# A change to a kernel

A Trainium2 kernel in Tile. Each change is traced through the code before it is run; then its result is given, and at the end why.

## The inputs

From the reference program:

~~~python
D_MODEL = 1024
BATCH = 1
SEQ = 512
DEPTH = 2
N_MIXERS = 2
S5_GROUP = 16
S5_GROUPS = D_MODEL // S5_GROUP
S5_STATE = 64
N_HEADS = 16
HEAD_DIM = D_MODEL // N_HEADS
IDX_HEADS = 8
IDX_DIM = 64
TOPK_MAX = 256
Q_BLOCK = 128
ROPE_THETA = 10000.0
D_FF = ((8 * D_MODEL // 3 + 255) // 256) * 256
N_S5 = (DEPTH + 1) // 2
N_DSA = DEPTH // 2
DSA_PROJ = 3 * D_MODEL + IDX_HEADS * IDX_DIM + IDX_DIM + IDX_HEADS
EPS = 1e-6
kernel_name = 'hybrid_s5_dsa_swiglu_trunk'
_drawn_inputs = setup_inputs
def setup_inputs(seed: int = 0) -> dict:
    key = jax.random.key(seed)
    ks = jax.random.split(key, 20)
    f32 = jnp.float32
    nrm = lambda k, shape, s: jax.random.normal(k, shape, f32) * s
    x = jax.random.normal(ks[0], (BATCH, SEQ, D_MODEL), f32)
    n_idx = jnp.arange(S5_STATE, dtype=f32)
    s5_lambda_re = -0.5 + nrm(ks[1], (N_S5, S5_GROUPS, S5_STATE), 0.01)
    s5_lambda_im = math.pi * n_idx[None, None, :] + nrm(ks[2], (N_S5, S5_GROUPS, S5_STATE), 0.01)
    s5_log_dt = jax.random.uniform(ks[3], (N_S5, S5_GROUPS), f32, math.log(1e-3), math.log(1e-1))
    s5_b_re = nrm(ks[4], (N_S5, S5_GROUPS, S5_STATE, S5_GROUP), (2 * S5_GROUP) ** -0.5)
    s5_b_im = nrm(ks[5], (N_S5, S5_GROUPS, S5_STATE, S5_GROUP), (2 * S5_GROUP) ** -0.5)
    s5_c_re = nrm(ks[6], (N_S5, S5_GROUPS, S5_GROUP, S5_STATE), (2 * S5_STATE) ** -0.5)
    s5_c_im = nrm(ks[7], (N_S5, S5_GROUPS, S5_GROUP, S5_STATE), (2 * S5_STATE) ** -0.5)
    s5_d = nrm(ks[8], (N_S5, D_MODEL), 1.0)
    s5_w_glu = nrm(ks[9], (N_S5, D_MODEL, 2 * D_MODEL), D_MODEL ** -0.5)
    dsa_w_in = nrm(ks[10], (N_DSA, D_MODEL, DSA_PROJ), D_MODEL ** -0.5)
    dsa_q_norm = 1.0 + nrm(ks[11], (N_DSA, HEAD_DIM), 0.02)
    dsa_k_norm = 1.0 + nrm(ks[12], (N_DSA, HEAD_DIM), 0.02)
    dsa_w_o = nrm(ks[13], (N_DSA, D_MODEL, D_MODEL), D_MODEL ** -0.5)
    ffn_w_gate_up = nrm(ks[14], (DEPTH, D_MODEL, 2 * D_FF), D_MODEL ** -0.5)
    ffn_w_down = nrm(ks[15], (DEPTH, D_FF, D_MODEL), D_FF ** -0.5)
    norm_mix = 1.0 + nrm(ks[16], (DEPTH, D_MODEL), 0.02)
    norm_ffn = 1.0 + nrm(ks[17], (DEPTH, D_MODEL), 0.02)
    return {'x': x, 's5_lambda_re': s5_lambda_re, 's5_lambda_im': s5_lambda_im, 's5_log_dt': s5_log_dt,
            's5_b_re': s5_b_re, 's5_b_im': s5_b_im, 's5_c_re': s5_c_re, 's5_c_im': s5_c_im,
            's5_d': s5_d, 's5_w_glu': s5_w_glu, 'dsa_w_in': dsa_w_in, 'dsa_q_norm': dsa_q_norm,
            'dsa_k_norm': dsa_k_norm, 'dsa_w_o': dsa_w_o, 'ffn_w_gate_up': ffn_w_gate_up,
            'ffn_w_down': ffn_w_down, 'norm_mix': norm_mix, 'norm_ffn': norm_ffn}
def setup_inputs(seed=0):
    import zlib
    import numpy as np
    out = dict(_drawn_inputs(seed))
    spreads = {}
    factors = {'s5_lambda_re': 8.0, 'dsa_q_norm': 8.0, 'dsa_k_norm': 8.0, 'norm_mix': 2.902}
    for name, (base, spread) in spreads.items():
        noise = np.random.default_rng([zlib.crc32(name.encode()), seed]).standard_normal(out[name].shape)
        drawn = base * np.exp(spread * noise) if base else spread * noise
        out[name] = jnp.asarray(drawn.astype(out[name].dtype))
    for name, factor in factors.items():
        out[name] = (out[name] * factor).astype(out[name].dtype)
    return out
~~~

## The kernel

This version passes the check below. Parts that the changes do not touch are left out, as marked.

~~~python
from contextlib import ExitStack
from functools import partial
import numpy as np
import concourse.bass as bass
import concourse.tile as tile
from concourse import mybir
from concourse.masks import make_identity
from concourse._compat import with_exitstack
F32 = mybir.dt.float32
F32R = mybir.dt.float32r
BF16 = mybir.dt.bfloat16
I32 = mybir.dt.int32
AF = mybir.ActivationFunctionType
ALU = mybir.AluOpType
AX = mybir.AxisListType
PSUM = bass.MemoryType.PSUM
P = 128
D = 1024
S = 512
KT = D // P
FF = 2816
FT = FF // P
EPS = 1e-6
TB = S // P
G = 64
H16 = 16
SP = 64
GP = G // 2
T8 = 8
NCH = S // T8
UN = 8
UGP = GP // UN
GLU_BLOCKS = (0, 5, 3, 2, 2, 2, 1, 1)
PIECES = ((0, 0, 0), (0, 3, 2), (0, 4, 2), (0, 4, 2), (1, 4, 3), (2, 4, 4), (1, 3, 2), (1, 3, 3))
VADD = (1, 2, 3, 4, 5, 6, 7)
WADD = ()
WSUB = ()
GLO = True
MACT = True
ROUND = 12582912.0
LOG2E = 1.4426950408889634
LN2_HI = 0.693359375
LN2_LO = -2.12194440e-4
EXPC = (1.9875691500e-4, 1.3981999507e-3, 8.3334519073e-3, 4.1665795894e-2, 1.6666665459e-1, 5.0000001201e-1)
TWO_PI = 0.6366197723675814
PIO2 = (1.5703125, 4.837512969970703125e-4, 7.549789948768648e-8)
SINC = (-1.9515295891e-4, 8.3321608736e-3, -1.6666654611e-1)
COSC = (2.443315711809948e-5, -1.388731625493765e-3, 4.166664568298827e-2)
NH = 16
HD = 64
IH = 8
TOPK = 128
FILL = -1.0e30
GONE = -3.0e38
NEG = 2.0**100
AHEAD = 2
NA = 15
NB = 4
def rope_consts():
    inv = (10000.0 ** (-np.arange(0, HD, 2) / HD)).astype(np.float32)
    ang = np.arange(S, dtype=np.float32)[:, None] * inv[None, :]
    cos = np.cos(ang).astype(np.float32)
    sin = np.sin(ang).astype(np.float32)
    return np.concatenate([cos, cos, -sin, sin], axis=1)
def braid(*steps):
    out, live = [None] * len(steps), list(enumerate(steps))
    while live:
        for it in list(live):
            try:
                next(it[1])
            except StopIteration as e:
                out[it[0]] = e.value
                live.remove(it)
    return out
class Small:
    def __init__(self, eng, pool, shape, tag):
        self.eng, self.pool, self.shape, self.tag, self.n = eng, pool, list(shape), tag, 0
    def new(self, dt=F32):
        self.n += 1
        return self.pool.tile(self.shape, dt, name=f"{self.tag}{self.n}")
    def tt(self, a, b, op, out=None):
        out = self.new() if out is None else out
        self.eng.tensor_tensor(out, a, b, op=op)
        return out
    def mul(self, a, b, out=None):
        return self.tt(a, b, ALU.mult, out)
    def add(self, a, b, out=None):
        return self.tt(a, b, ALU.add, out)
    def sub(self, a, b, out=None):
        return self.tt(a, b, ALU.subtract, out)
    def ts(self, a, s1, s2, op0, op1=None, out=None):
        out = self.new() if out is None else out
        if op1 is None:
            self.eng.tensor_scalar(out, a, s1, None, op0=op0)
        else:
            self.eng.tensor_scalar(out, a, s1, s2, op0=op0, op1=op1)
        return out
    def stt(self, a, s, b, op0, op1, out=None):
        out = self.new() if out is None else out
        self.eng.scalar_tensor_tensor(out, a, s, b, op0=op0, op1=op1)
        return out
    def exp_steps(self, x):
        x = self.ts(x, -87.0, 88.0, ALU.max, ALU.min)
        yield
        n = self.ts(x, LOG2E, ROUND, ALU.mult, ALU.add)
# ... lines 106 to 120 left out
    def exp(self, x):
        return braid(self.exp_steps(x))[0]
    def cos_sin_steps(self, th, out):
        ks, sq = (self.pool.tile([P, 2] + self.shape[1:], F32, name=n) for n in ("ks", "sq"))
# ... lines 125 to 172 left out
        a, b = (self.pool.tile([P, 2] + self.shape[1:], F32, name=f"cs{i}") for i in range(2))
# ... lines 174 to 178 left out
class Trunk:
    def __init__(self, tc, ctx):
        self.tc, self.nc = tc, tc.nc
        nc = tc.nc
        self.cp = ctx.enter_context(tc.tile_pool(name="const", bufs=1))
        self.xp = ctx.enter_context(tc.tile_pool(name="xp", bufs=1))
        self.hp = ctx.enter_context(tc.tile_pool(name="hp", bufs=1))
        self.wp = ctx.enter_context(tc.tile_pool(name="wp", bufs=3))
        self.ap = ctx.enter_context(tc.tile_pool(name="ap", bufs=1))
        self.tp = ctx.enter_context(tc.tile_pool(name="tp", bufs=2))
        self.pp = ctx.enter_context(tc.tile_pool(name="pp", bufs=4, space=PSUM))
        self.ident = self.cp.tile([P, P], F32, name="ident")
        make_identity(nc, self.ident)
        self.ones = self.cp.tile([P, P], F32, name="ones")
        nc.vector.memset(self.ones, 1.0)
        self.mean = self.cp.tile([P, 1], F32, name="mean")
        nc.vector.memset(self.mean, 1.0 / D)
        self.mhalf = self.cp.tile([P, 8], F32, name="mhalf")
# ... lines 197 to 199 left out
    def slot(self, tag, shape, name, dt=F32):
        return self.ap.tile(shape, dt, name=name, tag=tag)
    def scratch(self, k, shape, name, dt=F32):
        return self.xp.tile(shape, dt, name=name, tag=f"x{k}")
    def hslot(self, k, shape, name, dt=F32):
        return self.hp.tile(shape, dt, name=name, tag=f"h{k}")
    def tmp(self, tag, name=None):
        bufs = dict(A=2, B=2, ssq=1)[tag]
        return self.tp.tile([P, S], F32, name=name or tag, tag=tag, bufs=bufs)
    def acc(self, which=None):
        if which is None:
            self.turn = 1 - self.turn
            which = self.turn
        return self.pp.tile([P, S], F32, name=f"acc{which}", bufs=2)
    def tr(self):
        return self.pp.tile([P, S], F32, name="tr", bufs=2)
    def lg(self):
        return self.pp.tile([P, S], F32, name="lg", bufs=2)
    def wblock(self, src, nk, cols, lo_engine=None):
        nc = self.nc
        raw_t = self.wp.tile([P, KT * P], F32, name="w_raw", bufs=2)
        hi_t = self.wp.tile([P, KT * P], F32R, name="w_hi", bufs=3)
        lo_t = self.wp.tile([P, KT * P], F32R, name="w_lo", bufs=3)
        raw, hi, lo = (t[:, : nk * cols] for t in (raw_t, hi_t, lo_t))
        v = "p (k c) -> p k c"
        nc.sync.dma_start(out=raw.rearrange(v, k=nk), in_=src)
        nc.scalar.activation(hi, raw, AF.Copy)
        if lo_engine is None:
            nc.vector.tensor_tensor(lo, raw, hi, op=ALU.subtract)
        else:
            lo_engine.tensor_tensor(lo, raw, hi, op=ALU.subtract)
        return hi.rearrange(v, k=nk), lo.rearrange(v, k=nk)
    def mm3(self, out, whi, wlo, xx, start, stop):
        mm = self.nc.tensor.matmul
        mm(out, lhsT=whi, rhs=xx[:, 0], start=start, stop=False)
        mm(out, lhsT=whi, rhs=xx[:, 1], start=False, stop=False)
        mm(out, lhsT=wlo, rhs=xx[:, 0], start=False, stop=stop)
    def norm_split(self, gain):
        nc = self.nc
        h = []
        ssq = self.tmp("ssq")
        for k in range(KT):
            hk = self.hslot(k, [P, 2, S], f"h{k}", F32R)
            nc.scalar.activation(hk[:, 0], self.x[k], AF.Copy, scale=gain[:, k : k + 1])
            nc.vector.scalar_tensor_tensor(
                hk[:, 1], self.x[k], gain[:, k : k + 1], hk[:, 0], op0=ALU.mult, op1=ALU.subtract)
            if k == 0:
                nc.scalar.activation(ssq, self.x[k], AF.Square)
            else:
                sq = self.tmp("A", "sq")
                nc.scalar.activation(sq, self.x[k], AF.Square)
                nc.vector.tensor_tensor(ssq, ssq, sq, op=ALU.add)
            h.append(hk)
        pr = self.tr()
        for t in range(TB):
            nc.tensor.matmul(pr[:, t : t + 1], lhsT=ssq[:, t * P : (t + 1) * P], rhs=self.mean, start=True, stop=True)
        ms = self.cp.tile([P, TB], F32, name="ms")
        nc.vector.tensor_scalar(ms, pr[:, :TB], EPS, None, op0=ALU.add)
        rt = self.cp.tile([P, TB], F32, name="rt")
        nc.gpsimd.tensor_tensor(rt, ms, self.mhalf[:, :TB], op=ALU.pow)
        return h, rt
    def rinv_bcast(self, rt):
        nc = self.nc
        diag = self.tmp("A", "diag")
        for t in range(TB):
            nc.vector.tensor_scalar(diag[:, t * P : (t + 1) * P], self.ident, rt[:, t : t + 1], None, op0=ALU.mult)
        pb = self.tr()
        nc.tensor.matmul(pb, lhsT=self.ones, rhs=diag, start=True, stop=True)
        rinv = self.tmp("ssq", "rinv")
        nc.vector.tensor_copy(rinv, pb)
        return rinv
    def ffn(self, gain, w_gu, w_dn, after=None):
# ... lines 272 to 277 left out
        for f in range(NA):
            a.append(("a", f))
        for f in range(NA, FT):
            a.append(("b", (f - NA) // 2, (f - NA) % 2))
        at, big = [], {}
        for f in range(FT):
            ps = []
            for off in (0, FF):
                whi, wlo = self.wblock(gu[:, :, off + f * P : off + (f + 1) * P], KT, P)
                pt = self.acc()
                for k in range(KT):
                    self.mm3(pt, whi[:, k], wlo[:, k], h[k], k == 0, k == KT - 1)
                ps.append(pt)
            g = self.tmp("A", "g")
            nc.vector.tensor_tensor(g, ps[0], rinv, op=ALU.mult)
# ... lines 293 to 296 left out
            if a[f][0] == "a":
                t = self.slot(f"a{f}", [P, 2, S], f"f{f}", F32R)
            else:
                _, i, j = a[f]
                if i not in big:
# ... lines 302 to 304 left out
            nc.vector.tensor_tensor(t[:, 1], u, t[:, 0], op=ALU.subtract)
            at.append(t)
        for d in range(KT):
            pt = self.acc()
            f0 = 0
            for n in (8, 7, 7):
                whi, wlo = self.wblock(dn[:, f0 : f0 + n, d * P : (d + 1) * P], n, P)
                for j in range(n):
                    f = f0 + j
                    self.mm3(pt, whi[:, j], wlo[:, j], at[f], f == 0, f == FT - 1)
                f0 += n
            if after is not None and d > 0:
                after(d - 1)
            nc.vector.tensor_tensor(self.x[d], pt, self.x[d], op=ALU.add)
        if after is not None:
            after(KT - 1)
    def s5(self, gain_row, x_ap, lre, lim, ldt, b_re, b_im, c_re, c_im, d_ap, w_glu):
        nc, tc = self.nc, self.tc
        V, PL, AC, PE = nc.vector, nc.gpsimd, nc.scalar, nc.tensor
        ident = self.ident
        wg = w_glu.rearrange("(k p) f -> p k f", p=P)
        st = ExitStack()
        sp = st.enter_context(tc.tile_pool(name="s5s", bufs=1, side="right"))
        manual = ExitStack()
        E_ = mybir.EngineType
        manual.enter_context(tc.manual_schedule(engines={E_.PE, E_.DVE, E_.Activation, E_.Pool}))
        U = [self.hslot(i, [P, 16, NCH], f"U{i}") for i in range(4)]
        def Ug(g):
            return U[g // 16][:, g % 16]
# ... lines 334 to 339 left out
        Csw = sp.tile([P, G, H16], F32, name="Csw")
        Dd = self.hslot(7, [P, D], "Dd")
        pwt = sp.tile([P, 2, T8, GP], F32, name="pwt")
        qt = sp.tile([P, 2, T8, GP], F32, name="qt")
        qr, qi = qt[:, 0], qt[:, 1]
        qs = sp.tile([P, T8, GP], F32, name="qs")
        ephr = sp.tile([P, 6, GP], F32, name="ephr")
        ephi = sp.tile([P, 6, 2, GP], F32, name="ephi")
        r8 = sp.tile([P, GP], F32, name="r8")
# ... lines 349 to 351 left out
        ldt2 = sp.tile([GP, 2], F32, name="ldt2")
# ... lines 353 to 356 left out
        def load_x(j):
            for e in range(2):
                nc.sync.dma_start(out=xc[j][e * NCH : (e + 1) * NCH], in_=xv[e, :, j])
# ... lines 360 to 370 left out
        DR = P - 32
        nc.sync.dma_start(out=Dd[DR:], in_=d_ap.rearrange("(o d) -> o d", o=1).to_broadcast([32, D]))
        sgn = sp.tile([P, 1], F32, name="sgn")
        V.memset(sgn[:SP], 1.0)
        V.memset(sgn[SP:], -1.0)
        warm = sp.tile([P, 1], F32, name="warm")
        AC.activation(warm, self.mean, AF.Gelu_apprx_tanh)
        NG = UGP * 2 * H16
        CZ = [sp.tile([P, 2, UGP, 2, H16], F32, name=f"Cz{i}") for i in range(2)]
        MM = [self.slot(f"a{10 + i}", [P, T8, NG], f"M{i}") for i in range(2)]
        RT = self.scratch(7, [P, 2, UGP, NCH], "RT")
# ... lines 382 to 386 left out
        ldb = sp.tile([GP, 2, SP], F32, name="ldb")
        V.tensor_copy(ldb, ldt2.unsqueeze(2).to_broadcast([GP, 2, SP]))
        pp = self.lg()
# ... lines 390 to 392 left out
        prm = sp.tile([P, 3, GP], F32, name="prm")
        V.tensor_copy(prm.rearrange("p a b -> p (a b)"), pp[:, : 3 * GP])
        ss = sp.tile([P, T8 // 2], F32, name="ss")
        def square_tokens(j):
            junk = self.slot("a14", [P, D], "junk")
            AC.activation(junk, xc[j], AF.Square, accum_out=ss[:, j : j + 1])
        bi = self.scratch(2, [P, GP, H16], "bi")
        for i, t in ((0, Br), (1, bi)):
            pb = self.tr()
            for h in range(H16):
                PE.transpose(pb[:, h * GP : (h + 1) * GP], bst[i][:, :, h], ident[:GP, :GP])
            square_tokens(i)
            AC.activation(t, pb.rearrange("p (h g) -> p g h", h=H16), AF.Copy)
            for g2 in range(2):
                hs = slice(g2 * SP, (g2 + 1) * SP)
                PL.tensor_tensor(t[hs], t[hs], gb[hs, :, g2], op=ALU.mult)
        square_tokens(2)
        square_tokens(3)
# ... lines 411 to 413 left out
        ln = sp.tile(st2, F32, name="ln")
# ... lines 415 to 418 left out
        cs = sp.tile(st2, F32, name="cs")
        er = braid(sm.exp_steps(sm.mul(lr, dt)), sm.cos_sin_steps(sm.mul(li, dt), cs))[0]
        pw = [sp.tile([P, 3, GP], F32, name=f"pow{1 << i}") for i in range(3)]
        def two(a):
            return a.unsqueeze(1).to_broadcast(st2)
# ... lines 424 to 428 left out
        rj = sp.tile([P, T8 // 2], F32, name="rj")
        PL.tensor_tensor(rj, ss, self.mhalf[:, : T8 // 2], op=ALU.pow)
        PL.tensor_tensor(Bs, Br, bi, op=ALU.add)
        PL.tensor_tensor(Bd, bi, Br, op=ALU.subtract)
        dv = Dd[DR:].rearrange("p (g h) -> p g h", h=H16)
        PL.affine_select(out=dv, in_=dv, compare_op=ALU.is_equal, fill=0.0, base=-(P - H16 - DR),
                         pattern=[[0, G], [-1, H16]], channel_multiplier=1)
        t1 = self.scratch(3, [P, 2, T8 // 2, GP], "t1")
        t2 = self.scratch(4, [P, 2, T8 // 2, GP], "t2")
        def times(t, s0, d0, n, m):
            sh = [P, 2, n, GP]
            a, b = t1[:, :, :n], t2[:, :, :n]
            src = t[:, :, s0 : s0 + n]
            V.tensor_tensor(a, src, m[:, 0].unsqueeze(1).unsqueeze(1).to_broadcast(sh), op=ALU.mult)
            yield
            V.tensor_tensor(b, src[:, ::-1], m[:, 1:].unsqueeze(2).to_broadcast(sh), op=ALU.mult)
            yield
            V.tensor_tensor(t[:, :, d0 : d0 + n], a, b, op=ALU.add)
            yield
        def input_powers():
            a1, u1, u2 = (sp.tile(st2, F32, name=f"a1{i}") for i in range(3))
# ... lines 450 to 473 left out
        def rotation():
            e, co, si = er, cs[:, 0], cs[:, 1]
            for i in range(8):
                lv = i - 2
                s2 = sm.mul(si, si, sq[i % 2])
                o = (ephr[:, lv], ephi[:, lv, 1]) if lv >= 0 else cc[i]
                sm.stt(co, 2.0, si, ALU.mult, ALU.mult, o[1])
                yield
# ... lines 482 to 485 left out
                if i < 3:
                    e = sm.mul(e, e, r8 if i == 2 else None)
                co, si = o
        braid(input_powers(), rotation())
        def output_side(q):
            pc = self.acc()
            for k in range(4):
                PE.transpose(pc[:, k * P : (k + 1) * P], craw[:, q * 4 + k].rearrange("p a b -> p (a b)"), ident)
            return pc
        def output_side_out(q, pc, t, swap):
            for i in range(2):
                o, i_ = (slice(k * SP, (k + 1) * SP) for k in ((1 - i if swap else i), i))
                AC.activation(t[o, q * 32 : (q + 1) * 32].rearrange("p g h -> p (g h)"), pc[i_], AF.Copy, scale=sgn[o])
        xn = [self.slot(f"b{1 - i}", [P, G // 2, T8 // 2, H16], f"xn{i}") for i in range(2)]
        def normal(q):
            for j in range(T8 // 2):
                AC.activation(xn[q // 4][:, q % 4 * 8 : q % 4 * 8 + 8, j],
                              xc[j][:, q * P : (q + 1) * P].rearrange("p (g h) -> p g h", h=H16),
                              AF.Copy, scale=rj[:, j : j + 1])
        def tokens(q, dve=()):
            pu = self.tr()
            for i in range(4):
                g = q % 4 * 8 + 2 * i
                PE.transpose(pu[:, i * P : (i + 1) * P], xn[q // 4][:, g : g + 2].rearrange("p g j h -> p (g j h)"), ident)
            uv = U[q // 2][:, q % 2 * 8 : q % 2 * 8 + 8].rearrange("p (i g2) c -> p i g2 c", g2=2)
            pv = pu.rearrange("p (i e c) -> p i e c", i=4, e=2)
            for n, (g2, e) in enumerate(((0, 0), (0, 1), (1, 0), (1, 1))):
                o, i_ = uv[e * NCH : (e + 1) * NCH, :, g2], pv[g2 * NCH : (g2 + 1) * NCH, :, e]
                if n in dve:
                    V.tensor_copy(o, i_)
                else:
                    AC.activation(o, i_, AF.Copy)
        def powers():
            for n in (1, 2, 4):
                V.tensor_copy(pwt[:, :, n - 1], pw[n.bit_length() - 1][:, 0::2])
            for _ in times(pwt, 0, 2, 1, pw[1]):
                pass
            for _ in times(pwt, 0, 4, 3, pw[2]):
                pass
            V.tensor_tensor(t1[:, :, 0], pwt[:, :, 3], two(pw[2][:, 0]), op=ALU.mult)
            V.tensor_tensor(t2[:, :, 0], pwt[:, ::-1, 3], pw[2][:, 1:], op=ALU.mult)
            V.tensor_tensor(pwt[:, :, 7], t1[:, :, 0], t2[:, :, 0], op=ALU.add)
        def output_powers():
            for i in range(2):
                for g2 in range(2):
                    src = slice(g2 * SP, (g2 + 1) * SP)
                    dst = slice(i * SP, (i + 1) * SP)
                    AC.activation(pst[0][dst, :, g2::2], pwt[src, 0], AF.Copy)
                    AC.activation(pst[1][dst, :, g2::2], pwt[src, 1], AF.Copy, scale=(-1.0, 1.0)[i])
        sh4 = [P, UGP, T8, H16]
        flat = "p s h -> p (s h)"
        def tables(u):
            gs = slice(u * UGP, (u + 1) * UGP)
            def pw(t):
                return t[:, ::-1, gs].rearrange("p k g -> p g k").unsqueeze(3).to_broadcast(sh4)
            def tb(t):
                return t[:, gs].unsqueeze(2).to_broadcast(sh4)
            W = self.slot(f"a{8 + u % 2}", [P, 2, UGP, T8, H16], "W")
            k1 = self.scratch(0, sh4, "k1")
            k2 = self.scratch(1, sh4, "k2")
            V.tensor_tensor(k1, tb(Br), pw(qs), op=ALU.mult)
            V.tensor_tensor(k2, tb(Bs), pw(qi), op=ALU.mult)
            (PL if u in WSUB else V).tensor_tensor(W[:, 0], k1, k2, op=ALU.subtract)
            k2 = self.scratch(1, sh4, "k2")
            V.tensor_tensor(k2, tb(Bd), pw(qr), op=ALU.mult)
            (PL if u in WADD else V).tensor_tensor(W[:, 1], k1, k2, op=ALU.add)
            return W
        def turned(W):
            WT = self.slot("a12", [P, 2, UGP, P], "WT")
            for i in range(2):
                pt = self.tr()
                for j in range(UGP):
                    PE.transpose(pt[:, j * P : (j + 1) * P], W[:, i, j].rearrange(flat), ident)
                AC.activation(WT[:, i].rearrange("p a b -> p (a b)"), pt, AF.Copy)
            return WT
        def chunk_inputs(u, WT):
            ps = self.lg()
            S4 = ps.rearrange("p (i g c) -> p i g c", i=2, g=UGP)
            for i in range(2):
                for j in range(UGP):
                    for g2 in range(2):
                        hs = slice(g2 * SP, (g2 + 1) * SP)
                        PE.matmul(S4[hs, i, j], lhsT=WT[:, i, j, hs], rhs=Ug((u * UGP + j) * 2 + g2),
                                  start=True, stop=True)
            return S4
        def spread(u):
            cz = CZ[u % 2]
            for i in range(2):
                for g2 in range(2):
                    AC.activation(cz[g2 * SP : (g2 + 1) * SP, i, :, g2],
                                  Cst[i * SP : (i + 1) * SP, u * 8 + g2 : u * 8 + 8 : 2], AF.Copy)
        def lags(u, W):
            cz = CZ[u % 2]
            pk = self.tr()
            for j in range(UGP):
                o = pk[:, j * 2 * H16 : (j + 1) * 2 * H16]
                for i in range(2):
                    PE.matmul(o, lhsT=W[:, i, j].rearrange(flat), rhs=cz[:, i, j].rearrange("p a b -> p (a b)"),
                              start=i == 0, stop=i == 1)
            return pk
        def lags_out(u, pk):
            Kd = sp.tile([P, NG], F32, name="Kd", bufs=2)
            V.tensor_tensor(Kd, pk[:, :NG], Dd[:, u * NG : (u + 1) * NG], op=ALU.add)
            M = MM[u % 2]
            for i in range(T8):
                (AC if u == 0 and i % 2 and MACT else nc.sync).dma_start(out=M[0 : (i + 1) * H16, i], in_=Kd[(T8 - 1 - i) * H16 : P])
        def turns(u):
            gs = slice(u * UGP, (u + 1) * UGP)
            E = self.tp.tile([P, 2, UGP, NCH], F32, name="E", tag="A")
            PL.memset(E[:, 0, :, 0:1], 1.0)
            PL.memset(E[:, 1, :, 0:1], 0.0)
            for i in range(6):
                n = 1 << i
                sh = [P, 2, UGP, n]
                e1t = sp.tile([P, 2, UGP, NCH // 2], F32, name="e1")
                e2t = sp.tile([P, 2, UGP, NCH // 2], F32, name="e2")
                e1, e2 = e1t[:, :, :, :n], e2t[:, :, :, :n]
                mr = ephr[:, i, gs].unsqueeze(1).unsqueeze(3).to_broadcast(sh)
                mi = ephi[:, i, :, gs].unsqueeze(3).to_broadcast(sh)
                PL.tensor_tensor(e1, E[:, :, :, :n], mr, op=ALU.mult)
                PL.tensor_tensor(e2, E[:, ::-1, :, :n], mi, op=ALU.mult)
                PL.tensor_tensor(E[:, :, :, n : 2 * n], e1, e2, op=ALU.add)
            return E
        def turns_out(u, E):
            gs = slice(u * UGP, (u + 1) * UGP)
            ES = self.tp.tile([P, 2, UGP, NCH], F32, name="ES", tag="B")
            AC.activation(ES[:, 0], E[:, 1], AF.Copy)
            AC.activation(ES[:, 1], E[:, 1], AF.Copy, scale=-1.0)
            AC.activation(RT[:, u % 2, :, 1:], r8[:, gs].unsqueeze(2).to_broadcast([P, UGP, NCH - 1]), AF.Copy)
            return ES
        def scan(u, S4, E, ES, between=None):
            sh = [P, 2, UGP, NCH]
            X = self.scratch(5 + u % 2, [P, UGP, 2, NCH], "X")
            PL.memset(X[:, :, :, 0:1], 0.0)
            z1 = self.scratch(2, sh, "z1")
            z2 = self.scratch(3, sh, "z2")
# ... lines 622 to 635 left out
            for i in range(2):
                for g2 in range(2):
                    hs = slice(g2 * SP, (g2 + 1) * SP)
                    V.tensor_tensor(X[i * SP : (i + 1) * SP, :, g2, 1:], z1[hs, i, :, : NCH - 1],
                                    z2[hs, i, :, : NCH - 1], op=ALU.add)
            return X
        def readout(u, eng):
            VV = self.slot("a13", [P, 8, T8, H16], "VV")
            for b in range(2):
                g0 = u * 8 + b * 4
                v = VV[:, b * 4 : b * 4 + 4]
                def tb(t):
                    return t[:, g0 : g0 + 4].unsqueeze(2).to_broadcast(sh4)
                def pw(t):
                    return t[:, :, g0 : g0 + 4].rearrange("p k g -> p g k").unsqueeze(3).to_broadcast(sh4)
                k3 = self.scratch(5 + max(u % 2, u == 0), sh4, "k3")
                eng.tensor_tensor(v, tb(Cst), pw(pst[0]), op=ALU.mult)
                eng.tensor_tensor(k3, tb(Csw), pw(pst[1]), op=ALU.mult)
                (PL if u in VADD else eng).tensor_tensor(v, v, k3, op=ALU.add)
            return VV
        def outputs(u, b, X, VV):
            Mv = MM[u % 2].rearrange("p i (g h) -> p i g h", h=H16)
            py = self.acc()
            for j in range(4):
                o = py[:NCH, j * P : (j + 1) * P]
                PE.matmul(o, lhsT=Ug(u * 8 + b * 4 + j), rhs=Mv[:, :, b * 4 + j], start=True, stop=False)
                PE.matmul(o, lhsT=X[:, b * 2 + j // 2, j % 2], rhs=VV[:, b * 4 + j].rearrange("p i h -> p (i h)"),
                          start=False, stop=True)
            return py
        def gelu(b, py, yg):
            AC.activation(yg[:, :, b * 4 : b * 4 + 4].rearrange("p i g h -> p g i h"),
                          py[:NCH].rearrange("p (g i h) -> p g i h", g=4, i=T8), AF.Gelu_apprx_tanh)
        y = []
        def out(u, yg):
            pt = self.tr()
            for i in range(T8):
                PE.transpose(pt[:, i * NCH : (i + 1) * NCH], yg[:, i].rearrange("p g h -> p (g h)"), ident[:NCH, :NCH])
            yk = self.slot(f"a{u}", [P, 2, S], f"y{u}", F32R)
            pv = pt.rearrange("p (i c) -> p i c", c=NCH)
            hi = yk[:, 0].rearrange("p (c i) -> p i c", i=T8)
            lo = yk[:, 1].rearrange("p (c i) -> p i c", i=T8)
            AC.activation(hi, pv, AF.Copy)
            V.tensor_tensor(lo, pv, hi, op=ALU.subtract)
            y.append(yk)
        part, cut = {}, {}
        order = [(d, i) for d in reversed(range(KT)) for i in range(2)]
        cuts = [u for u in range(UN) for _ in range(GLU_BLOCKS[u])]
        cut.update(zip(order, cuts))
        ready = []
        done = [0]
        def refill():
            while len(ready) < min(len(order), done[0] + 3):
                n = len(ready)
                d, i = order[n]
                ready.append(self.wblock(wg[:, 0 : cuts[n], i * D + d * P : i * D + (d + 1) * P], cuts[n], P,
                                         PL if GLO else None))
        def glu_parts():
            for n, (d, i) in enumerate(order):
                whi, wlo = ready[n]
                if d // 2 not in part:
                    part[d // 2] = self.slot(f"b{d // 2}", [P, 2, 2, S], "part")
                pt = self.acc()
                for k in range(cuts[n]):
                    self.mm3(pt, whi[:, k], wlo[:, k], y[k], k == 0, k == cuts[n] - 1)
                    if k < cuts[n] - 1:
                        yield
                AC.activation(part[d // 2][:, d % 2, i], pt, AF.Copy)
                done[0] += 1
                yield
        def glu_sum(d, i, k0, k1):
            whi, wlo = self.wblock(wg[:, k0:k1, i * D + d * P : i * D + (d + 1) * P], k1 - k0, P)
            pt = self.acc()
            for k in range(k0, k1):
                self.mm3(pt, whi[:, k - k0], wlo[:, k - k0], y[k], k == k0, k == k1 - 1)
            return pt
        fill = glu_parts()
        def filler(n):
            for _ in range(n):
                next(fill, None)
        pc = [output_side(q) for q in range(2)]
        for q in range(2):
            output_side_out(q, pc[q], Cst, False)
        normal(0)
        tokens(0)
        spread(0)
        W = {0: tables(0)}
        E = {0: turns(0)}
        powers()
        PL.tensor_tensor(Dd[DR:], Dd[DR:], gb[DR:].rearrange("p a b c -> p (a b c)"), op=ALU.mult)
        WT = turned(W[0])
        S4 = {0: chunk_inputs(0, WT)}
        ES = {0: turns_out(0, E[0])}
        pk = lags(0, W[0])
        output_powers()
        for q in range(2):
            output_side_out(q, pc[q], Csw, True)
        W[1] = tables(1)
        VV = readout(0, PL)
        normal(1)
        tokens(1)
        spread(1)
        normal(2)
        for u in range(UN):
            more = u + 1 < UN
            X = scan(u, S4[u], E[u], ES[u], partial(lags_out, u, pk) if u == 0 else None)
            f = PIECES[u]
            if more:
                WT = turned(W[u + 1])
            if u + 2 < UN:
                tokens(u + 2)
            if more:
                S4[u + 1] = chunk_inputs(u + 1, WT)
            filler(f[0])
            if more:
                pk = lags(u + 1, W[u + 1])
                lags_out(u + 1, pk)
            filler(f[1])
            yg = self.slot("a14", [NCH, T8, 8, H16], "yg")
            for b in range(2):
                gelu(b, outputs(u, b, X, VV), yg)
            if more:
                E[u + 1] = turns(u + 1)
            if u + 2 < UN:
                W[u + 2] = tables(u + 2)
                spread(u + 2)
            if more:
                VV = readout(u + 1, V)
            refill()
            filler(f[2])
            out(u, yg)
            if more:
                ES[u + 1] = turns_out(u + 1, E[u + 1])
            for q in range(2 * u + 3, min(2 * u + 5, UN)):
                normal(q)
            refill()
            filler(GLU_BLOCKS[u] * u - sum(f))
        manual.close()
        xr = []
        xt = x_ap.rearrange("(t p) d -> p t d", p=P)
        for t in range(TB):
            r = self.slot(f"a{8 + t}", [P, D], f"xr{t}")
            nc.sync.dma_start(out=r, in_=xt[:, t])
            xr.append(r)
        self.x = []
        for k in range(KT):
            xk = self.xp.tile([P, S], F32, name=f"xk{k}", tag=f"x{k}")
            px = self.tr()
            for t in range(TB):
                PE.transpose(px[:, t * P : (t + 1) * P], xr[t][:, k * P : (k + 1) * P], ident)
            AC.activation(xk, px, AF.Copy)
            self.x.append(xk)
        for d in range(KT):
            ps = []
            for i in (1, 0):
                ps.append(glu_sum(d, i, cut[d, i], KT))
            sg = self.tmp("A", "sg")
            vl = self.tmp("B", "vl")
            V.tensor_tensor(sg, ps[0], part[d // 2][:, d % 2, 1], op=ALU.add)
            AC.activation(sg, sg, AF.Sigmoid)
            V.tensor_tensor(vl, ps[1], part[d // 2][:, d % 2, 0], op=ALU.add)
            V.tensor_tensor(vl, vl, sg, op=ALU.mult)
            V.tensor_tensor(self.x[d], self.x[d], vl, op=ALU.add)
        st.close()
    def rope(self, out, src, tab, t, nh, a, b):
        nc = self.nc
        H = HD // 2
        cosb = tab[:, t, 0:HD].unsqueeze(1).to_broadcast([P, nh, HD])
        nc.vector.tensor_tensor(a, src, cosb, op=ALU.mult)
        half = "p n (s d) -> p n s d"
        sinb = tab[:, t, HD : 2 * HD].rearrange("p (s d) -> p s d", s=2).unsqueeze(1).to_broadcast([P, nh, 2, H])
        nc.vector.tensor_tensor(b.rearrange(half, s=2), src.rearrange(half, s=2)[:, :, ::-1], sinb, op=ALU.mult)
        nc.vector.tensor_tensor(out, a, b, op=ALU.add)
    def dsa(self, gain, w_in, qg, kg, w_o, rope_ap):
        nc, tc = self.nc, self.tc
        V, PL, AC, PE = nc.vector, nc.gpsimd, nc.scalar, nc.tensor
# ... lines 811 to 813 left out
        sp = st.enter_context(tc.tile_pool(name="dsas", bufs=1, side="right", reuse_waits="tile"))
# ... lines 815 to 817 left out
        H = HD // 2
        for i, g in ((1, qg), (2, kg)):
            gbt = sp.tile([P, HD], F32, name=f"rope_g{i}")
            nc.sync.dma_start(out=gbt, in_=g.rearrange("(o d) -> o d", o=1).to_broadcast([P, HD]))
            for dst, src in ((slice(0, HD), slice(0, HD)), (slice(HD, HD + H), slice(H, HD)),
                             (slice(HD + H, 2 * HD), slice(0, H))):
                n = dst.stop - dst.start
                V.tensor_tensor(rtab[:, i, :, dst], rtab[:, 0, :, dst],
                                gbt[:, src].unsqueeze(1).to_broadcast([P, TB, n]), op=ALU.mult)
        itab, qtab, ktab = rtab[:, 0], rtab[:, 1], rtab[:, 2]
        masks = [sp.tile([P, (b + 1) * P], F32, name=f"mask{b}") for b in range(TB)]
        V.memset(masks[0], 0.0)
        PL.affine_select(out=masks[0], in_=masks[0], compare_op=ALU.is_ge, fill=-NEG, base=0,
                         pattern=[[-1, P]], channel_multiplier=1)
        r2 = sp.tile([P, TB], F32, name="r2")
        V.tensor_tensor(r2, rt, rt, op=ALU.mult)
        wsc = sp.tile([P, TB], F32, name="wsc")
        V.tensor_scalar(wsc, r2, float(IH**-0.5 * HD**-0.5), None, op0=ALU.mult)
        V.tensor_scalar(r2, r2, 1.0 / HD, None, op0=ALU.mult)
        wi = sp.tile([P, TB, IH], F32, name="wi")
        nsq = sp.tile([P, TB, NH], F32, name="nsq")
# ... lines 839 to 844 left out
        def weights(c0, n):
            nk = min(KT, KT * P // n)
            out = []
            for k0 in range(0, KT, nk):
                m = min(nk, KT - k0)
                whi, wlo = self.wblock(win[:, k0 : k0 + m, c0 : c0 + n], m, n, PL)
                out += [(whi[:, j], wlo[:, j]) for j in range(m)]
            return out
        def project(w, t, n):
            pt = self.acc(proj_bank[0])
            ts = slice(t * P, (t + 1) * P)
            for k, (whi, wlo) in enumerate(w):
                for i, (l, ww) in enumerate(((0, whi), (1, whi), (0, wlo))):
                    PE.matmul(pt[:, :n], lhsT=h[k][:, l, ts], rhs=ww, start=(k == 0 and i == 0),
                              stop=(k == KT - 1 and i == 2))
                if k == KT // 2 - 1:
                    yield
            return pt
        def whole(g):
            while True:
                try:
                    next(g)
                except StopIteration as e:
                    return e.value
        def head_norm(src, nh, t, out, scale):
            sqv = self.tmp("B", "hn_sq")[:, : nh * HD].rearrange("p (h d) -> p h d", d=HD)
            ms = sp.tile([P, 4], F32, name="hn_ms", bufs=2)
            for i in range(nh):
                AC.activation(sqv[:, i], src[:, i], AF.Square, accum_out=ms[:, i : i + 1])
            PL.tensor_scalar(ms[:, :nh], ms[:, :nh], r2[:, t : t + 1], EPS, op0=ALU.mult, op1=ALU.add)
            pw = sp.tile([P, 4], F32, name="hn_pw", bufs=2)
            PL.tensor_tensor(pw[:, :nh], ms[:, :nh], self.mhalf[:, :nh], op=ALU.pow)
            PL.tensor_scalar(out, pw[:, :nh], rt[:, t : t + 1], scale, op0=ALU.mult, op1=ALU.mult)
        def hv(ap, nh):
            return ap[:, : nh * HD].rearrange("p (h d) -> p h d", d=HD)
        def rope(src, tab, t, nh):
            ab = self.tmp("A", "rope_ab")
            ro = sp.tile([P, 4 * HD], F32, name="ro", bufs=3)
            self.rope(hv(ro, nh), src, tab, t, nh, hv(ab, nh), hv(ab[:, S // 2 :], nh))
            return ro
        def put_T(ro, t):
            pt = self.tr()
            for i in range(2):
                PE.transpose(pt[:, i * P : (i + 1) * P], ro[:, i * P : (i + 1) * P], self.ident)
            v = pt[:, : 2 * P].rearrange("p (i c) -> p i c", i=2)
            return v[:HD], v[HD:]
        half = slice(0, HD), slice(HD, P)
        def put_q(dst, ro, t, odd=1):
            ts = slice(t * P, (t + 1) * P)
            for e, v in enumerate(put_T(ro, t)):
                hi, lo = half[e * odd], half[1 - e * odd]
                AC.activation(dst[e][hi, :, ts], v, AF.Copy)
                V.tensor_tensor(dst[e][lo, :, ts], v, dst[e][hi, :, ts], op=ALU.subtract)
        def put_k(dst, low, ro, t):
            ts = slice(t * P, (t + 1) * P)
            for e, v in enumerate(put_T(ro, t)):
                AC.activation(dst[e][half[e], :, ts], v, AF.Copy)
                AC.activation(dst[e][half[1 - e], :, ts], v, AF.Copy)
                V.tensor_tensor(low[half[e], :, ts], v, dst[e][half[e], :, ts], op=ALU.subtract)
        def index_heads():
# ... lines 905 to 911 left out
            for t in range(TB):
                ts = slice(t * P, (t + 1) * P)
                pt = whole(project(w, t, n))
                put_q(qi[1], rope(hv(pt, 4), itab, t, 4), t, 0)
                kp = pt[:, 4 * HD : 5 * HD].rearrange("p (h d) -> p h d", d=HD)
                kf = sp.tile([P, 1], F32, name="kf", bufs=2)
# ... lines 918 to 920 left out
                V.tensor_scalar(wi[:, t], pt[:, 5 * HD : n], wsc[:, t : t + 1], None, op0=ALU.mult)
                pk = self.tr()[:HD, :P]
                PE.transpose(pk, kr, self.ident)
                AC.activation(ki[:HD, 0, ts], pk, AF.Copy)
                AC.activation(ki[HD:, 0, ts], pk, AF.Copy)
                V.tensor_tensor(ki[:HD, 1, ts], pk, ki[:HD, 0, ts], op=ALU.subtract)
        def score():
            for b in range(1, TB):
                L = (b + 1) * P
                sc = masks[b]
                for i in range(IH):
                    q = qi[i // 4][i % 2][:, (i % 4) // 2, b * P : L]
                    ps = self.lg()
                    PE.matmul(ps[:, :L], lhsT=q, rhs=ki[:, 0, :L], start=True, stop=False)
                    PE.matmul(ps[:, :L], lhsT=q[:HD], rhs=ki[:HD, 1, :L], start=False, stop=True)
                    rl = sp.tile([P, S], F32, name="pe", bufs=4)
                    AC.activation(rl[:, :L], ps[:, :L], AF.Relu)
                    if i == 0:
                        V.tensor_scalar(sc, rl[:, :L], wi[:, b, 0:1], None, op0=ALU.mult)
                    else:
                        V.scalar_tensor_tensor(sc, rl[:, :L], wi[:, b, i : i + 1], sc, op0=ALU.mult, op1=ALU.add)
                    if i == IH - 1:
                        PL.affine_select(out=sc[:, b * P : L], in_=sc[:, b * P : L], compare_op=ALU.is_ge, fill=FILL,
                                         base=0, pattern=[[-1, P]], channel_multiplier=1)
                    yield
        def select():
            for b in range(1, TB):
                sc = masks[b]
                for r in range(TOPK // 8):
                    m8 = sp.tile([P, 8], F32, name="m8", bufs=4)
                    V.max(m8, sc)
                    V.match_replace(out=sc, in_to_replace=m8, in_values=sc, imm_value=GONE)
                    if r == TOPK // 8 - 1:
                        V.tensor_scalar(sc, sc, GONE / 2, -NEG, op0=ALU.is_gt, op1=ALU.mult)
                    yield
        def values(s):
            w = weights(2 * D + s * 4 * HD, 4 * HD)
            for t in range(TB):
                pt = whole(project(w, t, 4 * HD))
                AC.activation(vv[t][:, s * 4 * HD : (s + 1) * 4 * HD], pt[:, : 4 * HD], AF.Copy, scale=rt[:, t : t + 1])
                yield
        qk = {}
        late = []
        def flush():
            while late:
                late.pop()()
        def queries_keys(s):
# ... lines 968 to 971 left out
            for j in range(2 * TB):
# ... lines 973 to 980 left out
                else:
                    fk = sp.tile([P, 4], F32, name="fk", bufs=2)
# ... lines 983 to 986 left out
                flush()
                late.append(nxt)
                yield
        oo = []
        def outputs(s):
            if s == 2:
                return [self.slot(t, [P, 2, S], f"o{t}", F32R) for t in ("a10", "a11")]
            ob = self.slot({0: "b0", 1: "b1", 3: "b3"}[s], [P, 2, 2, S], f"ob{s}", F32R)
            return [ob[:, 0], ob[:, 1]]
        steps = [(s, b, i) for s in range(4) for b in range(TB) for i in range(4)]
        rs = sp.tile([P, 4, TB, 4], F32, name="rs")
        prob, po = {}, {}
        def scores(n):
            s, b, i = steps[n]
            q, k, kl = qk[s]
            L = (b + 1) * P
            bs = slice(b * P, L)
            pr, e = i // 2, i % 2
            pl = self.lg()
            PE.matmul(pl[:, :L], lhsT=q[e][:, pr, bs], rhs=k[e][:, pr, :L], start=True, stop=False)
            PE.matmul(pl[:, :L], lhsT=q[e][half[e], pr, bs], rhs=kl[half[e], pr, :L], start=False, stop=True)
            pe = sp.tile([P, S], F32, name="pe", bufs=4)
            nm = sp.tile([P, 1], F32, name="nm", bufs=4)
            V.tensor_tensor_reduce(out=pe[:, :L], in0=pl[:, :L], in1=masks[b], scale=nsq[:, b, s * 4 + i : s * 4 + i + 1],
                                   scalar=-GONE, op0=ALU.add, op1=ALU.min, accum_out=nm)
            sm = sp.tile([P, 1], F32, name="sm", bufs=4)
            AC.activation(pe[:, :L], pe[:, :L], AF.Exp, bias=nm, scale=-1.0, accum_out=sm)
            V.reciprocal(rs[:, s, b, i : i + 1], sm)
            prob[n] = pe
        def turn(n):
            s, b, i = steps[n]
            L = (b + 1) * P
            pt = self.tr()
            pe = prob.pop(n)
            for j in range(b + 1):
                PE.transpose(pt[:, j * P : (j + 1) * P], pe[:, j * P : (j + 1) * P], self.ident)
            pT = sp.tile([P, S], F32, name="pT", bufs=3)
            AC.activation(pT[:, :L], pt[:, :L], AF.Copy)
            prob[n] = pT
        def weigh(n):
            s, b, i = steps[n]
            if i == 0:
                po[s, b] = self.acc(1)
            pT = prob.pop(n)
            for j in range(b + 1):
                PE.matmul(po[s, b][:, i * HD : (i + 1) * HD], lhsT=pT[:, j * P : (j + 1) * P],
                          rhs=vv[j][:, (s * 4 + i) * HD : (s * 4 + i + 1) * HD], start=(j == 0), stop=(j == b))
            if i == 3:
                ot = self.tmp("B", "ot")
                V.tensor_tensor(hv(ot, 4), hv(po[s, b], 4), rs[:, s, b].unsqueeze(2).to_broadcast([P, 4, HD]), op=ALU.mult)
                po[s, b] = ot
        def finish(n):
# ... lines 1039 to 1041 left out
            if b == 0:
                oo.extend(outputs(s))
            bs = slice(b * P, (b + 1) * P)
            ot = po[s, b]
            pt = self.tr()
            for pr in range(2):
                PE.transpose(pt[:, pr * P : (pr + 1) * P], ot[:, pr * P : (pr + 1) * P], self.ident)
# ... lines 1049 to 1053 left out
        def attend(n):
            for d, f in stages:
                if 0 <= n + d < len(steps):
                    f(n + d)
        def out_proj(half):
            for d in range(KT):
                whi, wlo = self.wblock(wo[:, half * 4 : half * 4 + 4, d * P : (d + 1) * P], 4, P)
                pt = self.acc(0)
                for j in range(4):
                    self.mm3(pt, whi[:, j], wlo[:, j], oo[half * 4 + j], j == 0, j == 3)
                    if j == 1:
                        flush()
                        yield
                V.tensor_tensor(self.x[d], pt, self.x[d], op=ALU.add)
                yield
        def mix(a, b, na, nb):
            live = True
            while live:
                live = False
                for g, n in ((a, na), (b, nb)):
                    for _ in range(n):
                        live = next(g, self) is not self or live
# ... lines 1076 to 1096 left out
    def store(self, out, k):
        nc = self.nc
        pt = self.tr()
        for t in range(TB):
            nc.tensor.transpose(pt[:, t * P : (t + 1) * P], self.x[k][:, t * P : (t + 1) * P], self.ident)
        o = self.tmp("A", "o")
        nc.scalar.activation(o, pt, AF.Copy)
        nc.sync.dma_start(out=out.rearrange("(t p) d -> p t d", p=P)[:, :, k * P : (k + 1) * P],
                          in_=o.rearrange("p (t c) -> p t c", c=P))
# ... lines 1106 to 1109 left out
):
# ... lines 1111 to 1113 left out
    grow = m.cp.tile([3 * KT, P], F32, name="grow")
    for i, a in enumerate((norm_ffn[0], norm_mix[1], norm_ffn[1])):
        nc.sync.dma_start(out=grow[i * KT : (i + 1) * KT], in_=a.rearrange("(k p) -> k p", p=P))
    gains = m.cp.tile([P, 3 * KT], F32, name="gains")
# ... lines 1118 to 1123 left out
_INS = [
# ... lines 1125 to 1128 left out
_OUTS = [((1, 512, 1024), "float32")]
def kernel(**inputs):
# ... lines 1131 to 1139 left out
    for name, a in named.items():
        arrays[f"in_{name}_dram"] = a
        args.append(nc.dram_tensor(f"in_{name}_dram", a.shape, _mybir.dt.from_np(a.dtype), kind="ExternalInput").ap())
    for i, (shape, dtype) in enumerate(_OUTS):
        dt = _mybir.dt.from_np(_np.dtype(dtype))
        args.append(nc.dram_tensor(f"out_{i}_dram", shape, dt, kind="ExternalOutput").ap())
# ... lines 1146 to 1150 left out
~~~

## The check

Each version is built for the chip and then run in the instruction-level simulator with its race detector on. The run must end, and the outputs must be finite and agree with the reference within bounds. A version can fail by a data race, a semaphore race, a deadlock, NaN or inf, wrong values, a read of memory that it has not written, or a refusal by the build. The simulator fills memory that was never written with NaN and refuses most reads of bytes that still belong to an earlier tile. Tile gives a tile its slot at its first write; tiles of one tag take their slots in the order in which the code first writes them, while other ready work may be reordered; a deadlock over slots is found when the kernel is built. The race detector takes semaphore waits and drains, with what follows from them, as order. Queue order serves between TensorE's matmuls and transposes, except in the row-tile case below; on another engine it does not order a compute instruction's write after an earlier compute instruction's read, whatever the distance. It also counts as data races, when nothing orders them, two engines on one PSUM bank and 32-partition quadrant, reads included; two matmuls from different row tiles of one tiling mode into one bank and quadrant; and two Pool instructions in which different Q7 cores both read or both write the same 16 partitions, the cores being counted from each operand's start partition. A wait on an engine's compute instruction covers its earlier compute instructions. Most reads of SBUF or PSUM bytes last written under another tensor's name are refused, padding included.

## Change 1, to the kernel above

~~~diff
--- before.py
+++ after.py
@@ -30,8 +30,9 @@
 NCH = S // T8
 UN = 8
 UGP = GP // UN
-GLU_BLOCKS = (0, 5, 3, 2, 2, 2, 1, 1)
-PIECES = ((0, 0, 0), (0, 3, 2), (0, 4, 2), (0, 4, 2), (1, 4, 3), (2, 4, 4), (1, 3, 2), (1, 3, 3))
+GLU_BLOCKS = (0, 4, 4, 2, 2, 1, 1, 2)
+WARM = {}
+PIECES = ((0, 0, 0), (0, 2, 1), (0, 4, 2), (0, 3, 2), (0, 4, 3), (0, 3, 2), (0, 3, 3), (0, 7, 4))
 VADD = (1, 2, 3, 4, 5, 6, 7)
 WADD = ()
 WSUB = ()
@@ -678,17 +679,28 @@
             V.tensor_tensor(lo, pv, hi, op=ALU.subtract)
             y.append(yk)
         part, cut = {}, {}
-        order = [(d, i) for d in reversed(range(KT)) for i in range(2)]
+        order = [(d, i) for top, n in ((KT, 4), (4, 2), (2, 2)) for i in range(2) for d in reversed(range(top - n, top))]
         cuts = [u for u in range(UN) for _ in range(GLU_BLOCKS[u])]
         cut.update(zip(order, cuts))
-        ready = []
-        done = [0]
+        groups, n = [], 0
+        while n < len(order):
+            m = n + 1
+            while m < len(order) and cuts[m] == cuts[n] and order[m][1] == order[n][1] and (m - n + 1) * cuts[n] <= KT:
+                m += 1
+            groups.append((n, m))
+            n = m
+        ready, done = {}, [0]
+        fetched = [0]
         def refill():
-            while len(ready) < min(len(order), done[0] + 3):
-                n = len(ready)
-                d, i = order[n]
-                ready.append(self.wblock(wg[:, 0 : cuts[n], i * D + d * P : i * D + (d + 1) * P], cuts[n], P,
-                                         PL if GLO else None))
+            while fetched[0] < min(len(groups), done[0] + 3):
+                n, m = groups[fetched[0]]
+                fetched[0] += 1
+                d, i = order[m - 1]
+                whi, wlo = self.wblock(wg[:, 0 : cuts[n], i * D + d * P : i * D + (d + m - n) * P], cuts[n], (m - n) * P,
+                                       PL if GLO else None)
+                for b in range(n, m):
+                    c = slice((m - 1 - b) * P, (m - b) * P)
+                    ready[b] = whi[:, :, c], wlo[:, :, c]
         def glu_parts():
             for n, (d, i) in enumerate(order):
                 whi, wlo = ready[n]
@@ -700,7 +712,8 @@
                     if k < cuts[n] - 1:
                         yield
                 AC.activation(part[d // 2][:, d % 2, i], pt, AF.Copy)
-                done[0] += 1
+                if n + 1 == groups[done[0]][1]:
+                    done[0] += 1
                 yield
         def glu_sum(d, i, k0, k1):
             whi, wlo = self.wblock(wg[:, k0:k1, i * D + d * P : i * D + (d + 1) * P], k1 - k0, P)
@@ -712,6 +725,11 @@
         def filler(n):
             for _ in range(n):
                 next(fill, None)
+        def warm_up(at):
+            if WARM.get(at):
+                pt = self.tr()
+                for _ in range(WARM[at]):
+                    PE.transpose(pt[:, :P], ident, ident)
         pc = [output_side(q) for q in range(2)]
         for q in range(2):
             output_side_out(q, pc[q], Cst, False)
@@ -722,6 +740,7 @@
         E = {0: turns(0)}
         powers()
         PL.tensor_tensor(Dd[DR:], Dd[DR:], gb[DR:].rearrange("p a b c -> p (a b c)"), op=ALU.mult)
+        warm_up("w")
         WT = turned(W[0])
         S4 = {0: chunk_inputs(0, WT)}
         ES = {0: turns_out(0, E[0])}
@@ -746,19 +765,19 @@
             if more:
                 S4[u + 1] = chunk_inputs(u + 1, WT)
             filler(f[0])
-            if more:
-                pk = lags(u + 1, W[u + 1])
-                lags_out(u + 1, pk)
             filler(f[1])
+            warm_up(u)
             yg = self.slot("a14", [NCH, T8, 8, H16], "yg")
             for b in range(2):
                 gelu(b, outputs(u, b, X, VV), yg)
             if more:
+                pk = lags(u + 1, W[u + 1])
                 E[u + 1] = turns(u + 1)
             if u + 2 < UN:
                 W[u + 2] = tables(u + 2)
                 spread(u + 2)
             if more:
+                lags_out(u + 1, pk)
                 VV = readout(u + 1, V)
             refill()
             filler(f[2])
~~~

### Trace

1. Hunks in order.
 - Constants: `GLU_BLOCKS`, `PIECES` change and `WARM = {}` is added. They steer the generator steps and the `acc0`/`acc1` tiles.
 - `order`, `groups`, `ready`, `fetched`, `refill`: the order of (d, i) pairs changes, and several column blocks share one `wblock` (tags `w_raw`, `w_hi`, `w_lo`).
 - `glu_parts`: `done[0]` now counts groups.
 - `warm_up` and its two calls: a `tr` tile with PE transposes.
 - Main loop: `lags(u + 1)` moves after `gelu`; `lags_out(u + 1)` moves after `tables`/`spread`. This touches the `tr` bank, `W`, `CZ`, `Kd`, `MM`.

2. Counts. `GLU_BLOCKS` sums to 0+4+4+2+2+1+1+2 = 16, equal to `len(order)`: 4*2 + 2*2 + 2*2 = 16. Does every (d, i) appear once? n=0..3 is i=0, d=7,6,5,4; n=4..7 is i=1, same d; n=8,9 is i=0, d=3,2; n=10,11 is i=1; n=12,13 is i=0, d=1,0; n=14,15 is i=1. All 16 pairs appear. `cuts` is 1×4, 2×4, 3×2, 4×2, 5, 6, 7, 7. `glu_sum(d, i, cut[d, i], KT)` supplies the remaining k for each pair, at least one block since the largest cut is 7. The sum remains complete.

3. Groups by hand. n=0: m grows to 4, where the cut changes: (0,4). n=4: four blocks at cut 2, (7-4+1)*2 = 8 ≤ 8: (4,8). n=8: (8,10), 6 ≤ 8. n=10: (10,12), 8 ≤ 8. Then (12,13) and (13,14). n=14: 2*7 = 14 > 8, so (14,15) and (15,16). That gives eight groups, each with `nk * cols` at most 1024 = `KT * P`, so `t[:, : nk * cols]` stays inside the tile.

4. Does each block get its own columns? `d, i = order[m - 1]` is the lowest d. For group (0,4): d=4, source columns 512..1024, cols=512. b=0 (d=7) takes `slice(3P, 4P)`, source columns 896..1024, which is d=7. b=3 (d=4) takes `slice(0, P)`. For group (10,12): d=2, i=1, source 1024+256..1024+512; b=10 (d=3) takes the upper half. Correct. `whi[:, :, c]` then `whi[:, k]` is a [128,128] stationary operand with unit step, and only columns that the DMA, the ScalarE copy and the Pool subtract wrote are read.

5. Do the pieces keep pace with y? A block of cut c yields c times: c-1 inside the k loop and once after the copy. Iteration u therefore must consume `GLU_BLOCKS[u] * u` steps: 0, 4, 8, 6, 8, 5, 6, 14. The sums of PIECES are 0, 3, 6, 5, 7, 5, 6, 11, leaving 0, 1, 2, 1, 1, 0, 0, 3. None is negative. Iteration u thus runs exactly the blocks of cut u, reading `y[0..u-1]`, and `y[u-1]` was appended by `out(u - 1, yg)`. No index error and no unwritten y; all 16 blocks end by u=7.

6. Is `ready[n]` always present, and can a slot wait be circular? Refill at u=0: done=0 fetches groups 0,1,2. u=1 runs group 0 (`filler(2)`, `filler(1)`, then 1): done=1 at its end. u=2 uses group 1; its first refill fetches group 3; done=2. u=3 uses group 2, fetches 4; done=3. u=4 uses group 3, fetches 5; done=4. u=5 uses group 4 and fetches 6; `filler(2)` makes done=5, and the second refill fetches 7. u=6 uses group 5. u=7 uses groups 6 and 7. Every fetch precedes its use.
 Group g is fetched only when g < done+3, so the matmuls of group g-3, owner of its `w_hi`/`w_lo` slot of three, are already in program order. `w_raw` has two slots, freed by the ScalarE copy and Pool subtract issued inside the earlier `wblock`. The test `n + 1 == groups[done[0]][1]` last fires at n=15 with `groups[7][1]` = 16; nothing indexes `groups[8]`.

7. Do the part tiles collide with `xn` on tags b0 and b1? xn[0] is b1, read by `tokens(0..3)`, the last at u=1. The first b1 part is n=8 at u=3. xn[1] is b0, read last by `tokens(7)` at u=5 (`tokens(u + 2)`), ahead of the fillers; the first b0 part is n=12, written at the end of that block in u=5. For b2 the first write is n=2, reached by `filler(f[2])` at u=1; b3 is n=0 at u=1. Before the change, pieces (0,3,2) put the first b2 write (n=4) in the same `filler(f[2])` call, so no earlier release is demanded there, whatever the omitted allocations are.
 `part[...][:, d % 2, i]` is written for both i and both d%2 before the final reads, so no quarter stays unwritten.

8. Accumulators. A block in flight over a pause holds one `acc` tile. For example at u=5, `filler(3)` stops inside n=12; `outputs` then takes one tile of the other tag and the second slot of the same tag, both emptied by `gelu`. The block is resumed later and copied before its tag needs a third tile. No circular wait. Each block writes its whole bank with `start` only at k=0, and the paused bank is its own, so no other `start` clears its written-bits; the Trainium skill's PSUM page puts that clearing within one bank.

9. The moved lags. `pk = self.tr()` is now held from after `gelu` until `lags_out`. Does another `tr` tile intervene? Between them are `turns` (Pool), `tables` (VectorE, WSUB and WADD empty) and `spread` (ScalarE); none calls `tr`. `out(u, yg)` and the next `turned` come after the VectorE read. Earlier `tr` tiles of `turned` and `tokens` have their copies issued already. No slot cycle.
 The matmuls read `W[u+1]`, tag a{8+(u+1)%2}; `tables(u + 2)` takes the other tag, whose last reader `lags(u)` was issued one iteration before. `spread(u + 2)` writes `CZ[u % 2]`, while `lags(u + 1)` reads `CZ[(u+1) % 2]`, filled by `spread(u + 1)` earlier.

10. The moved `lags_out(u + 1)` writes `Kd` and DMAs into `MM[(u+1) % 2]`. The previous reader is `outputs(u - 1)`, and `outputs(u)` reads the other M. The next reader `outputs(u + 1)` comes in the next iteration, after these DMAs in program order, so the dependence is tracked as before. Could VectorE order make a cycle? `lags_out` waits on PE `lags`, which follows `outputs(u)`; that needs X, VV(u) and M(u), all from instructions issued earlier. `readout(u + 1, V)` follows and needs `outputs(u)` to free a13, also earlier. The `between` use at u=0 takes the pk of `lags(0)`; the partial binds it before reassignment. The rest of `scan` is left out, but neither its call nor its inputs change.

11. `warm_up`: `WARM.get(at)` is None for "w" and each u, so no tile and no instruction is made. New names `m`, `n`, `groups` at function level are not read by any printed closure as free variables except `groups`. No pool grows: all tile shapes and buffer counts stay. `PL` subtract on [128, up to 1024] SBUF operands is the same legal operation from partition 0, so each Q7 core keeps its own partitions.

12. Weighing. No fault was met. The riskiest new access is the matmul on `whi[:, :, c]` of a shared weight block; it closes with `c = slice((m - 1 - b) * P, (m - b) * P)` matching the descending d, and with `done[0] + 3` guarding the three slots. The delayed `lags_out` closes because no `tr()` call lies between it and `lags`. The remaining risk lies in omitted lines. The forecast is that the version passes.

Verdict before the run: it passes the check (chance of passing: 94 in 100).

### Result

The version passed the check.

## Why change 1 passed

A near version deadlocked:

~~~text
DeadlockException: Deadlock detected!
Tile xr2_2036 (needed by I-2037, InstDMACopy from kernel.py::796) is waiting for a slot of tag 'a10' of pool 'ap' (bufs=1); all of that tag's slots are held by M0_142.
Tile xr3_2038 (needed by I-2039, InstDMACopy from kernel.py::796) is waiting for a slot of tag 'a11' of pool 'ap' (bufs=1); all of that tag's slots are held by M1_143.
Tile part_1136 (needed by I-1144, InstActivation from kernel.py::714) is waiting for a slot of tag 'b0' of pool 'ap' (bufs=1); all of that tag's slots are held by xn1_378.
[cut]
~~~

From that version to this one:

~~~diff
--- before.py
+++ after.py
@@ -680,5 +680,5 @@
             y.append(yk)
         part, cut = {}, {}
-        order = [(d, i) for i in range(2) for d in reversed(range(KT))]
+        order = [(d, i) for top, n in ((KT, 4), (4, 2), (2, 2)) for i in range(2) for d in reversed(range(top - n, top))]
         cuts = [u for u in range(UN) for _ in range(GLU_BLOCKS[u])]
         cut.update(zip(order, cuts))
~~~

The tight place is tag `b0` of pool `ap`, which has one slot shared by `xn1` and `part[0]`, the tile for d=1 and d=0. `xn1` is read by `tokens(4)` to `tokens(7)`; `tokens(u + 2)` runs the last of these at u=5. In the passing version, the line `for top, n in ((KT, 4), (4, 2), (2, 2))` puts d=1 first at n=12, whose cut is 5. Its copy is the fifth step at u=5, inside `filler(f[2])`, after `tokens(7)`.

The near version lists all eight d for i=0 first. There n=6 is d=1 with cut 2, and its copy is the sixth step at u=2, inside `filler(f[2])`. At that point `normal(7)` and `tokens(5)` to `tokens(7)` are still to come in the manually scheduled order, so the copy waits for a slot whose holder is released only by later work. The message names this directly: `part_1136` waits for `b0`, held by `xn1_378`. The `a10` and `a11` waits of the `xr` tiles on M0 and M1 are likely consequences, since they come after the unit loop.

The rule, a single-slot tag waiting on a holder with later readers, comes from the code and the message.

On a chip. No chip run of this version is shown, and a pass in the simulator leaves that open.

The trace in hindsight. The forecast was right. Step 7 decided it: it placed the last read of `xn[1]` in `tokens(7)` at u=5 and the first `b0` part write at n=12 in u=5, the exact relation that the near version breaks. The recounts of blocks, groups, fetches and step totals agree with the code. Step 12 named the matmul on the shared weight columns as the riskiest new access and weighed the delayed `lags_out` next, while the near run points at step 7. Step 10 set aside the omitted part of `scan`; step 7 left unseen allocations on `b2` and `b3` aside. The pass settles these doubts for the build and the simulator only.

To carry over. When a change reorders work whose output tiles share a one-slot tag with earlier tiles under a manual schedule, find for each tag the iteration of the new tile's first write and check that every write and read of the old tile is issued before it.
